# A change to a kernel

A Trainium2 kernel in Tile for eight cores. Each change is traced through the code before it is run; then its result is given, and at the end why.

## The inputs

From the reference program:

~~~python
D_MODEL = 1024
BATCH = 1
SEQ = 256
DEPTH = 1
PLE_DIM = 256
HEAD_DIM = 64
NSA_HEADS = 8
NSA_KV_GROUPS = 2
NSA_GROUP_SIZE = NSA_HEADS // NSA_KV_GROUPS
NSA_CMP_LEN = 32
NSA_CMP_STRIDE = 16
NSA_SLC_BLOCK = 64
NSA_SLC_TOPK = 16
NSA_LOCAL_BLOCKS = 2
NSA_WINDOW = 512
DSA_HEADS = 8
IDX_HEADS = 8
IDX_DIM = 32
DSA_TOPK_MAX = 256
Q_BLOCK = 128
REL_BUCKETS = 32
REL_MAX_EXACT = 16
REL_MAX_DIST = 128
N_EXPERTS = 32
TOP_K = 4
D_FF = 1024
SWIGLU_LIMIT = 7.0
SWIGLU_ALPHA = 1.702
MOE_ROWS = 256
EPS = 1e-6
NEG_INF = -1e30
NSA_W = NSA_HEADS * HEAD_DIM
DSA_W = DSA_HEADS * HEAD_DIM
IN_SPLITS = (NSA_W, 6 * NSA_KV_GROUPS * HEAD_DIM, 3 * NSA_HEADS, DSA_W, DSA_W, DSA_W,
             IDX_HEADS * IDX_DIM, IDX_DIM, IDX_HEADS, D_MODEL, D_MODEL)
D_IN = sum(IN_SPLITS)
kernel_name = "hybrid_nsa_dsa_moe_block"
~~~

The reference program's inputs, by name, type and shape, before any split over the cores:

~~~text
x: bfloat16 [1, 256, 1024]
p: bfloat16 [1, 1, 256, 256]
w_in: bfloat16 [1, 1024, 5184]
g_mix: bfloat16 [1, 1024]
g_q_nsa: bfloat16 [1, 64]
g_k_nsa: bfloat16 [1, 64]
g_q_dsa: bfloat16 [1, 64]
g_k_dsa: bfloat16 [1, 64]
pe_ck: bfloat16 [1, 32, 64]
w_ck1: bfloat16 [1, 32, 64, 64]
w_ck2: bfloat16 [1, 64, 64]
pe_cv: bfloat16 [1, 32, 64]
w_cv1: bfloat16 [1, 32, 64, 64]
w_cv2: bfloat16 [1, 64, 64]
w_branch_a: bfloat16 [1, 512, 1024]
w_branch_b: bfloat16 [1, 512, 1024]
w_out: bfloat16 [1, 1024, 1024]
rel_bias: bfloat16 [32, 16]
g_ffn: bfloat16 [1, 1024]
w_router: bfloat16 [1, 1024, 32]
b_router: bfloat16 [1, 32]
w_e1: bfloat16 [1, 32, 1024, 2048]
b_e1: bfloat16 [1, 32, 2048]
w_e2: bfloat16 [1, 32, 1024, 1024]
b_e2: bfloat16 [1, 32, 1024]
g_ple: bfloat16 [1, 1024]
w_ple: bfloat16 [1, 256, 1024]
w_ple_gate: bfloat16 [1, 1024, 1024]
~~~

## The kernel

This version passes the check below. Parts that the changes do not touch are left out, as marked.

~~~python
import math
import numpy as np
import ml_dtypes
from concourse import mybir
import concourse.bass as bass
BF = mybir.dt.bfloat16
F32 = mybir.dt.float32
HF = mybir.dt.float16
I32 = mybir.dt.int32
ALU = mybir.AluOpType
ACTF = mybir.ActivationFunctionType
AX = mybir.AxisListType
A8 = ("core_a", "core_b", "hbm")
GROUPS = [list(range(8))]
NEG = -1e30
CAP = 64
EPS = 1e-6
# ... lines 18 to 29 left out
def dump(tc, name, ap):
    pass
def _constants():
# ... lines 33 to 37 left out
    oh = np.zeros((33, 512), np.float32)
    oh[bucket, np.arange(512)] = (n >= 0)
    oh[32] = np.where(n < 0, NEG, 0.0)
    iota = np.broadcast_to(np.arange(1, CAP + 1, dtype=np.float32), (128, CAP))
    return iota.astype(ml_dtypes.bfloat16), oh.astype(ml_dtypes.bfloat16)
def kernel(tc, ins, outs):
    nc = tc.nc
    V, S, G, T = nc.vector, nc.scalar, nc.gpsimd, nc.tensor
    out = outs[0]
    pid = nc.partition_id()
    grp = pid // 4
    iota_np, oh_np = _constants()
    iota_d = nc.inline_tensor(iota_np, name="k_iota")
    oh_d = nc.inline_tensor(oh_np, name="k_oh")
# ... lines 52 to 66 stand in the diff
        nc.scalar.dma_start(out=x_sb[:, 1, :], in_=xin[:, 1, :])
        vrow = kp.tile([32, 128], BF, name="vrow")
        V.memset(vrow[:], 0.0)
        nc.scalar.dma_start(out=vrow[0:8, :], in_=ins["g_mix"][0].rearrange("(k p) -> k p", p=128))
        gmx = kp.tile([128, 8], F32, name="gmx")
        vecT = kp.tile([128, 32], F32, name="vecT")
        ones = kp.tile([128, 128], BF, name="ones")
        zero = kp.tile([128, 480], BF, name="zero")
        ident = kp.tile([128, 128], BF, name="ident")
        flip = kp.tile([128, 128], BF, name="flip")
        upper = kp.tile([128, 128], BF, name="upper")
        identh = kp.tile([128, 128], HF, name="identh")
        onesf = kp.tile([128, 128], F32, name="onesf")
        iota = kp.tile([128, CAP], BF, name="iota")
        V.memset(ones[:], 1.0)
        V.memset(zero[:], 0.0)
        V.memset(onesf[:], 1.0)
        def select(dst, src, n, sign, cm, base, op, fill):
            G.affine_select(out=dst, in_=src, pattern=[[sign, n]], compare_op=op, fill=fill, base=base,
                            channel_multiplier=cm)
        select(ident[:], ones[:], 128, -1, 1, 0, ALU.is_equal, 0.0)
        bd = kp.tile([128, 4], F32, name="bd")
        sel32 = kp.tile([128, 32], BF, name="sel32")
        rep32 = kp.tile([32, 4, 32], F32, name="rep32")
        band = kp.tile([32, 224], BF, name="band")
# ... lines 92 to 102 left out
        sc = kp.tile([128, 8], F32, name="sc")
# ... lines 104 to 108 left out
        gq = vecT[:, 24:25]
        gk = vecT[:, 25:26]
# ... lines 111 to 113 left out
        def load_chunk(pool, c):
            if c == 12:
                t = pool.tile([128, 8, 1024], BF, name="wch")
                src = ins["w_ple_gate"][0].rearrange("(k p) c -> p k c", p=128)
            elif c % 3 == 2:
                t = pool.tile([128, 8, 1024], BF, name="wch")
                src = ins["w_e2"][0, c // 3].rearrange("(k p) d -> p k d", p=128)
            else:
                h = c % 3
                t = pool.tile([128, 4, 2048], BF, name="wch")
                src = ins["w_e1"][0, c // 3].rearrange("(k p) f -> p k f", p=128)[:, 4 * h:4 * h + 4]
            part = t.shape[1] // 4
            for q in range(4):
                d = nc.sync.dma_start(out=t[:, q * part:(q + 1) * part], in_=src[:, q * part:(q + 1) * part])
                if len(stream) >= 3:
                    tc.add_manual_dep(d.ins, stream[-3].ins.name,
# ... lines 130 to 135 left out
        p1 = ph1b.__enter__()
        p1b = p1
        ph1a = tc.tile_pool(name="ph1a", bufs=1, side="right")
        p1 = ph1a.__enter__()
        with tc.tile_pool(name="ps1", bufs=1, space=bass.MemoryType.PSUM) as pp:
            def ps_tr(shape, name, dt=HF):
                return pp.tile(shape, dt, name=name, tag="tr", bufs=2)
            def ps_mm(shape, name):
                return pp.tile(shape, F32, name=name, tag="mm", bufs=4)
            def ps_acc(shape, name):
                return pp.tile(shape, F32, name=name, tag="acc", bufs=2)
            def allgather(dst, src):
                with tc.collective(replica_groups=GROUPS, shared_outs=[dst], sems=1) as cc:
                    (recv,) = cc.sems
                    inc = cc.remote_dma_broadcast_einops(dst, src, remote_sem=recv, repeat="R p f -> S p R f")
                    cc.wait_inc(recv, inc, acquire=[dst])
            win = ins["w_in"][0].rearrange("(k p) c -> p k c", p=128)
            wIk = p1.tile([128, 8, 40], BF, name="wIk")
            wIq = p1.tile([128, 8, 256], BF, name="wIq")
            wA = p1.tile([128, 8, 512], BF, name="wA")
            wC = p1.tile([128, 8, 2, 64], BF, name="wC")
            wG = p1.tile([128, 8, 2, 128], BF, name="wG")
            wg3 = p1.tile([128, 8, 3], BF, name="wg3")
            nc.sync.dma_start(out=wIk[:], in_=win[:, :, 3096:3136])
            nc.sync.dma_start(out=wIq[:], in_=win[:, :, 2840:3096])
            oh = p1.tile([33, 512], BF, name="oh")
            rb = p1.tile([33, 2], BF, name="rb")
            V.memset(rb[:], 1.0)
            nc.gpsimd.dma_start(out=rb[0:32, 0:1], in_=ins["rel_bias"][:, bass.ds(pid, 1)])
            nc.gpsimd.dma_start(out=rb[0:32, 1:2], in_=ins["rel_bias"][:, bass.ds(pid + 8, 1)])
            nc.gpsimd.dma_start(out=oh[:], in_=oh_d[:, :])
            nc.gpsimd.dma_start(out=vrow[8:16, :], in_=ins["g_ffn"][0].rearrange("(k p) -> k p", p=128))
            nc.gpsimd.dma_start(out=vrow[16:24, :], in_=ins["g_ple"][0].rearrange("(k p) -> k p", p=128))
            nc.gpsimd.dma_start(out=vrow[24:25, 0:64], in_=ins["g_q_nsa"][0:1, :])
            nc.gpsimd.dma_start(out=vrow[24:25, 64:128], in_=ins["g_q_dsa"][0:1, :])
# ... lines 171 to 199 stand in the diff
            nc.sync.dma_start(out=wO[:], in_=ins["w_out"][0].rearrange("(k p) c -> p k c", p=128))
            wR = p1b.tile([128, 32], BF, name="wR")
            bR = p1b.tile([128, 32], BF, name="bR")
            pt = kp.tile([32, 256], BF, name="pt")
            for c in range(4):
                load_chunk(wmp, c)
            def warm(n, lhs, rhs):
                w = ps_acc([128, 512], "warm")
                for _ in range(n):
                    T.matmul(w[:, :rhs.shape[-1]], lhs, rhs, start=True, stop=True)
            hT = p1.tile([128, 8, 256], HF, name="hT")
            xT = p1.tile([128, 8, 256], BF, name="xT")
            sqj = p1.tile([128, 1024], BF, name="sqj")
            ssx = p1.tile([128, 2], F32, name="ssx")
            msx = p1.tile([128, 2], F32, name="msx")
            rsx = p1.tile([128, 2], F32, name="rsx")
            hrs = p1.tile([128, 2], F32, name="hrs")
            wk = p1.tile([128, 8, 32], F32, name="wk")
            wkh = p1.tile([128, 8, 4, 32], HF, name="wkh")
            wkl = p1.tile([128, 8, 4, 32], HF, name="wkl")
            ho = p1.tile([128, 8, 32], F32, name="ho")
            hoh = p1.tile([128, 8, 32], HF, name="hoh")
            hol = p1.tile([128, 8, 32], HF, name="hol")
            ikh = p1.tile([128, 256], HF, name="ikh")
            ikl = p1.tile([128, 256], HF, name="ikl")
            iq = p1.tile([128, 2, 4, 32], F32, name="iq")
            iqh = p1.tile([128, 2, 4, 32], HF, name="iqh")
            iql = p1.tile([128, 2, 4, 32], HF, name="iql")
            iw = p1.tile([32, 8], F32, name="iw")
            iwm = p1.tile([128, 2, 4], F32, name="iwm")
            iws = p1.tile([128, 2], F32, name="iws")
            selw32 = p1.tile([128, 2, 32], F32, name="selw32")
            rl = p1.tile([128, 2, 256], F32, name="rl")
            rdg = p1.tile([128, 2, 128], F32, name="rdg")
            rbc = p1.tile([128, 256], F32, name="rbc")
# ... lines 235 to 240 stand in the diff
                warm(8, ones[:], zero[:])
                gps = ps_tr([128, 8], "gps", BF)
                T.transpose(gps[:], vrow[0:8, :], ident[0:8, 0:8])
                V.tensor_copy(gmx[:], gps[:])
                V.tensor_copy(rep32[:], ident[0:32, 0:32].unsqueeze(1).to_broadcast([32, 4, 32]))
                for z in range(4):
                    r = slice(32 * z, 32 * z + 32)
                    V.tensor_copy(sel32[r, :], ident[r, r])
                xq = [pp.tile([128, 4, 256], BF, name=f"xq{q}", tag="mm", bufs=4) for q in range(2)]
# ... lines 250 to 255 stand in the diff
                S.copy(wkh[:], wk4)
                V.tensor_tensor(ho[:], xT[:, :, bass.ds(pid * 32, 32)], gb8, ALU.mult)
                V.tensor_copy(hoh[:], ho[:])
                V.tensor_tensor(hol[:], ho[:], hoh[:], ALU.subtract)
                V.tensor_tensor(wkl[:], wk4, wkh[:], ALU.subtract)
                for i in range(2):
                    S.activation(sqj[:], x_sb[:, i, :], ACTF.Square, accum_out=ssx[:, i:i + 1])
                iqps = ps_mm([128, 2, 32], "iqps")
                for b in range(2):
                    for n, hh in enumerate((hoh, hol)):
                        for k in range(8):
                            T.matmul(iqps[:, b, :], wIq[:, k, b * 128:(b + 1) * 128], hh[:, k, :],
                                     start=(n == 0 and k == 0), stop=(n == 1 and k == 7))
                ikps = ps_mm([128, 256], "ikps")
                for k in range(8):
                    T.matmul(ikps[:], wkh[:, k].rearrange("p a b -> p (a b)"), xT[:, k, :], start=(k == 0), stop=False)
                V.tensor_tensor(iq[:], iqps[:].unsqueeze(2).to_broadcast([128, 2, 4, 32]),
                                bd[:].unsqueeze(1).unsqueeze(3).to_broadcast([128, 2, 4, 32]), ALU.mult)
                V.tensor_copy(iqh[:], iq[:])
# ... lines 275 to 293 stand in the diff
                for i in range(2):
                    T.matmul(rbc_ps[:, i * 128:(i + 1) * 128], onesf[:], rdg[:, i, :], start=True, stop=True)
                sps0 = ps_mm([128, 256], "sidx0")
                sps1 = ps_mm([128, 256], "sidx1")
                for b, sp in ((0, sps0), (1, sps1)):
                    for n, (l, r) in enumerate(((iqh, ikh), (iql, ikh), (iqh, ikl))):
                        T.matmul(sp[:], l[:, b].rearrange("p a b -> p (a b)"), r[:], start=(n == 0), stop=(n == 2))
                V.tensor_tensor(iwm[:], iwr[:], bd[:].unsqueeze(1).to_broadcast([128, 2, 4]), ALU.mult)
# ... lines 302 to 499 stand in the diff
            nc.gpsimd.dma_start(out=bR[:], in_=ins["b_router"][0:1, :].partition_broadcast(128))
            nc.gpsimd.dma_start(out=vecb[0:64, :], in_=ins["b_e1"][0].rearrange("e (k p) -> (e k) p", p=128))
            nc.gpsimd.dma_start(out=vecb[64:96, :], in_=ins["b_e2"][0].rearrange("e (k p) -> (e k) p", p=128))
            nc.gpsimd.dma_start(out=iota[:], in_=iota_d[:, :])
            nc.gpsimd.dma_start(out=pt[:], in_=ins["p"][0, 0])
            ph1a.__exit__(None, None, None)
            p1 = p1b
            wlp = late.__enter__()
            for c in range(4, 8):
                load_chunk(wlp, c)
            allgather(all_o[:], mine_o[:])
            bps_ = ps_tr([128, 96], "bps", BF)
            T.transpose(bps_[:], vecb[:], ident[0:96, 0:96])
            V.tensor_copy(bT[:], bps_[:])
            warm(24, identh[:], mine_o[:])
            bps = []
            for j, wt in enumerate((wBa, wBb)):
                ps = ps_mm([128, 256], f"br{j}")
                bps.append(ps)
                for r in range(8):
                    T.matmul(ps[:], wt[:, r, :], all_o[:, r, :], start=(r == 0), stop=(r == 7))
            mrg = p1.tile([128, 2, 256], F32, name="mrg")
            for j in range(2):
                V.scalar_tensor_tensor(mrg[:, j, :], tg[:, j, :], 1.0, bps[j][:], ALU.add, ALU.mult)
            mine_m = kp.tile([128, 256], HF, name="mine_m")
# ... lines 525 to 592 left out
            for i in range(2):
# ... lines 594 to 600 left out
                V.scalar_tensor_tensor(em[:, i, :], ex[:, i, :], 1.0, msk[:, i, :], ALU.mult, ALU.mult,
                                       accum_out=es[:, i:i + 1])
# ... lines 603 to 622 left out
        with tc.tile_pool(name="ph2", bufs=2) as p2:
# ... lines 624 to 626 left out
            with tc.tile_pool(name="ps2", bufs=1, space=bass.MemoryType.PSUM) as pq:
                yT = [pq.tile([128, 2, 256], F32, name=f"yT{b}") for b in range(4)]
                def gather(e):
                    ps = pq.tile([128, 8, CAP], F32, name=f"xg{e}", tag="ab"[e % 2])
# ... lines 631 to 636 left out
                for e in range(4):
# ... lines 638 to 645 left out
                    for k in range(8):
                        for h in range(2):
                            for f in range(8):
                                c0 = h * 1024 + f * 128
# ... lines 650 to 664 left out
                    def bias(c0):
# ... lines 666 to 692 left out
                for b in range(4):
                    dst = yb[:, b // 2, :, 2 * (b % 2):2 * (b % 2) + 2, :].rearrange("p s d t -> p d s t")
                    src = yT[b][:].rearrange("p d (s t) -> p d s t", s=8)
# ... lines 696 to 700 left out
            for hf in range(2):
                ybv = yb[:, hf].rearrange("p s d t -> p s (d t)")
                yov = yown[:, hf].rearrange("p d t -> p (d t)")
                with tc.collective(replica_groups=GROUPS, shared_outs=[yov], shared_ins=[ybv], sems=1) as cc:
                    (recv,) = cc.sems
                    inc = cc.remote_dma_broadcast_einops(yov, ybv, remote_sem=recv, reduce="R p S f -> S p f", op=ALU.add)
                    cc.wait_inc(recv, inc, acquire=[yov], acquire_for_writing=[ybv])
            with tc.tile_pool(name="ps3", bufs=1, space=bass.MemoryType.PSUM) as pr3:
# ... lines 709 to 742 left out
                oT = p2.tile([128, 8, 32], BF, name="oTf", bufs=1)
# ... lines 744 to 757 left out
~~~

## The check

Each version is built for the chip and then run in the instruction-level simulator with its race detector on. The run must end, and the outputs must be finite and agree with the reference within bounds. A version can fail by a data race, a semaphore race, a deadlock, NaN or inf, wrong values, a read of memory that it has not written, or a refusal by the build. The simulator fills memory that was never written with NaN and refuses most reads of bytes that still belong to an earlier tile. Tile gives a tile its slot at its first write; tiles of one tag take their slots in the order in which the code first writes them, while other ready work may be reordered; a deadlock over slots is found when the kernel is built.

## Change 1, to the kernel above

~~~diff
--- before.py
+++ after.py
@@ -52,15 +52,28 @@
     u_d = nc.dram_tensor("k_u", [2, 512], BF)
     with tc.tile_pool(name="keep", bufs=1) as kp, \
          tc.tile_pool(name="wmain", bufs=4) as wmp:
-        def rsqrt(dst, src, pool, shape, tag):
+        def rsqrt_steps(dst, src, pool, shape, tag):
             y = pool.tile(shape, F32, name=f"rsq_y_{tag}", bufs=1)
             a = pool.tile(shape, F32, name=f"rsq_a_{tag}", bufs=1)
-            V.tensor_scalar(a[:].bitcast(I32), src.bitcast(I32), 1, None, ALU.arith_shift_right)
-            V.tensor_scalar(y[:].bitcast(I32), a[:].bitcast(I32), -1.0, float(0x5F3759DF), ALU.mult, ALU.add)
-            for it in range(2):
-                V.tensor_tensor(a[:], y[:], y[:], ALU.mult)
-                V.scalar_tensor_tensor(a[:], a[:], -0.5, src, ALU.mult, ALU.mult)
-                V.scalar_tensor_tensor(dst if it == 1 else y[:], a[:], 1.5, y[:], ALU.add, ALU.mult)
+            steps = [
+                lambda: V.tensor_scalar(a[:].bitcast(I32), src.bitcast(I32), 1, None, ALU.arith_shift_right),
+                lambda: V.tensor_scalar(y[:].bitcast(I32), a[:].bitcast(I32), -1.0, float(0x5F3759DF), ALU.mult, ALU.add),
+            ]
+            for o in (y[:], dst):
+                steps += [
+                    lambda: V.tensor_tensor(a[:], y[:], y[:], ALU.mult),
+                    lambda: V.scalar_tensor_tensor(a[:], a[:], -0.5, src, ALU.mult, ALU.mult),
+                    lambda o=o: V.scalar_tensor_tensor(o, a[:], 1.5, y[:], ALU.add, ALU.mult),
+                ]
+            return steps
+        def rsqrt(*args):
+            for st in rsqrt_steps(*args):
+                st()
+        def interleave(*seqs):
+            for n in range(max(len(q) for q in seqs)):
+                for q in seqs:
+                    if n < len(q):
+                        q[n]()
         x_sb = kp.tile([128, 2, 1024], BF, name="x_sb")
         xin = ins["x"][0].rearrange("(i p) d -> p i d", p=128)
         nc.sync.dma_start(out=x_sb[:, 0, :], in_=xin[:, 0, :])
@@ -171,29 +184,28 @@
             nc.gpsimd.dma_start(out=vrow[25:26, 0:64], in_=ins["g_k_nsa"][0:1, :])
             nc.gpsimd.dma_start(out=vrow[25:26, 64:128], in_=ins["g_k_dsa"][0:1, :])
             nc.gpsimd.dma_start(out=vrow[26:27, :], in_=ins["g_ffn"][0:1, bass.ds(pid * 128, 128)])
-            col = 0
-            for base, dyn in ((0, pid), (1304, pid), (512 + 256, grp), (1816, pid), (512 + 512, grp),
-                              (512 + 384, grp), (512 + 640, grp), (2328, pid)):
-                nc.sync.dma_start(out=wA[:, :, col:col + 64], in_=win[:, :, bass.ds(base + dyn * 64, 64)])
-                col += 64
-            for j in range(2):
-                nc.sync.dma_start(out=wC[:, :, j, :], in_=win[:, :, bass.ds(512 + 128 * j + grp * 64, 64)])
             wck = p1.tile([128, 2, 16, 64], BF, name="wck")
             wc2 = p1.tile([64, 2, 64], BF, name="wc2")
             pe = p1.tile([16, 2, 2, 64], BF, name="pe")
+            def load_a(cols):
+                for col, base, dyn in cols:
+                    nc.sync.dma_start(out=wA[:, :, col:col + 64], in_=win[:, :, bass.ds(base + dyn * 64, 64)])
+            for j in range(2):
+                nc.sync.dma_start(out=wC[:, :, j, :], in_=win[:, :, bass.ds(512 + 128 * j + grp * 64, 64)])
+            load_a(((0, 0, pid), (64, 1304, pid), (128, 512 + 256, grp), (192, 1816, pid), (256, 512 + 512, grp)))
             for j, nm in ((0, "ck"), (1, "cv")):
                 for h in range(2):
                     nc.sync.dma_start(out=wck[64 * h:64 * h + 64, j],
                                       in_=ins["w_%s1" % nm][0, 16 * h:16 * h + 16].rearrange("l d e -> d l e"))
+                nc.gpsimd.dma_start(out=pe[:, j], in_=ins["pe_%s" % nm][0].rearrange("(h l) d -> l h d", h=2))
+            load_a(((320, 512 + 384, grp), (384, 512 + 640, grp), (448, 2328, pid)))
+            for j, nm in ((0, "ck"), (1, "cv")):
                 nc.gpsimd.dma_start(out=wc2[:, j, :], in_=ins["w_%s2" % nm][0])
-                nc.gpsimd.dma_start(out=pe[:, j], in_=ins["pe_%s" % nm][0].rearrange("(h l) d -> l h d", h=2))
             nc.gpsimd.dma_start(out=wg3[:], in_=win[:, :, bass.ds(1280 + pid * 3, 3)])
             for j in range(2):
                 nc.sync.dma_start(out=wG[:, :, j, :], in_=win[:, :, bass.ds(3136 + 1024 * j + pid * 128, 128)])
             wBa = p1b.tile([128, 8, 128], BF, name="wBa")
             wBb = p1b.tile([128, 8, 128], BF, name="wBb")
-            G.memset(wBa[64:128], 0.0)
-            G.memset(wBb[0:64], 0.0)
             nc.sync.dma_start(out=wBa[0:64], in_=ins["w_branch_a"][0].rearrange("(r d) c -> d r c", d=64))
             nc.sync.dma_start(out=wBb[64:128], in_=ins["w_branch_b"][0].rearrange("(r d) c -> d r c", d=64))
             wO = p1b.tile([128, 8, 128], BF, name="wO")
@@ -235,6 +247,51 @@
             acc = p1.tile([32, 256], F32, name="acc")
             gb8 = gmx[:].unsqueeze(2).to_broadcast([128, 8, 32])
             wk4 = wk[:].unsqueeze(2).to_broadcast([128, 8, 4, 32])
+            m8 = p1.tile([32, 8], F32, name="m8")
+            mine_p = kp.tile([32, 256], BF, name="mine_p")
+            pens = p1b.tile([32, 8, 256], BF, name="pens")
+            u_sb = p1.tile([2, 512], BF, name="u_sb")
+            toep = p1.tile([128, 2, 384], BF, name="toep")
+            wCd = p1.tile([128, 8, 2, 2, 64], BF, name="wCd")
+            Z = p1.tile([128, 2, 16, 16], HF, name="Z")
+            vS = p1.tile([128, 2, 128], HF, name="vS")
+            vW = p1.tile([128, 2, 128], HF, name="vW")
+            vD = p1.tile([128, 2, 128], HF, name="vD")
+            vC = p1.tile([128, 128], HF, name="vC")
+            kS = p1.tile([128, 256], HF, name="kS")
+            kW = p1.tile([128, 256], HF, name="kW")
+            kD = p1.tile([128, 256], HF, name="kD")
+            kC = p1.tile([128, 16], HF, name="kC")
+            Pc = p1.tile([128, 2, 128], HF, name="Pc")
+            P = p1.tile([128, 2, 3, 256], HF, name="P")
+            sq = p1.tile([128, 2, 5, 64], F32, name="sq")
+            ssq = p1.tile([128, 2, 5], F32, name="ssq")
+            rq = p1.tile([128, 2, 5], F32, name="rq")
+            qn = p1.tile([128, 2, 5, 64], HF, name="qn")
+            gt3 = p1.tile([128, 2, 3], F32, name="gt3")
+            qT = p1.tile([128, 256], HF, name="qT")
+            hd = p1.tile([64, 2, 15], HF, name="hd")
+            pc = p1.tile([64, 2], F32, name="pc")
+            hu = p1.tile([64, 2, 15], F32, name="hu")
+            ht = p1.tile([64, 2, 15], F32, name="ht")
+            kcf = p1.tile([15, 64], F32, name="kcf")
+            kcq = p1.tile([15, 64], F32, name="kcq")
+            kcs = p1.tile([15, 1], F32, name="kcs")
+            kcr = p1.tile([15, 1], F32, name="kcr")
+            kcn = p1.tile([15, 64], HF, name="kcn")
+            tg = p1b.tile([128, 2, 256], HF, name="tg")
+            tgf = p1.tile([128, 2, 256], F32, name="tgf")
+            sums = p1.tile([128, 2, 4], F32, name="sums")
+            gts = p1.tile([128, 2, 4], F32, name="gts")
+            mx = p1.tile([128, 2, 4], F32, name="mx")
+            rs = p1.tile([128, 2, 4], F32, name="rs")
+            mine_o = kp.tile([128, 256], HF, name="mine_o")
+            V.memset(gts[:], 1.0)
+            G.tensor_copy(wCd[:], wC[:].unsqueeze(3).to_broadcast([128, 8, 2, 2, 64]))
+            for t in (kS, kW, kD, kC, Pc, vS, vW, vD, vC):
+                G.memset(t[:], 0.0)
+            G.memset(wBa[64:128], 0.0)
+            G.memset(wBb[0:64], 0.0)
             EN = mybir.EngineType
             with tc.manual_schedule(engines={EN.PE, EN.DVE, EN.Activation}):
                 S.activation(iws[0:1, 0:1], ones[0:1, 0:1], ACTF.Exp)
@@ -250,6 +307,9 @@
                 for i in range(2):
                     for k in range(8):
                         T.transpose(xq[k // 4][:, k % 4, i * 128:(i + 1) * 128], x_sb[:, i, k * 128:(k + 1) * 128], ident[:])
+                warm(9, ones[:], zero[:])
+                V.tensor_copy(identh[:], ident[:])
+                V.tensor_copy(band[:, 96:128], ident[0:32, 0:32])
                 V.tensor_tensor(wk[:], wIk[:, :, 0:32], gb8, ALU.mult)
                 S.copy(xT[:, 0:4, :], xq[0][:])
                 V.tensor_copy(xT[:, 4:8, :], xq[1][:])
@@ -275,19 +335,30 @@
                 V.tensor_tensor(iql[:], iq[:], iqh[:], ALU.subtract)
                 for k in range(8):
                     T.matmul(ikps[:], wkl[:, k].rearrange("p a b -> p (a b)"), xT[:, k, :], start=False, stop=(k == 7))
-                iwps = ps_mm([32, 8], "iwps")
+                iwps = ps_tr([32, 8], "iwps", F32)
                 for n, hh in enumerate((hoh, hol)):
                     for k in range(8):
                         T.matmul(iwps[:], hh[:, k, :], wIk[:, k, 32:40], start=(n == 0 and k == 0), stop=(n == 1 and k == 7))
+                u_ps = ps_tr([2, 512], "u_ps", F32)
+                T.matmul(u_ps[:], rb[:], oh[:], start=True, stop=True)
                 V.tensor_scalar(msx[:], ssx[:], 1.0 / 1024, EPS, ALU.mult, ALU.add)
-                rsqrt(rsx[:], msx[:], p1, [128, 2], "x")
+                def ht_step(k):
+                    return lambda: V.tensor_scalar(hT[:, k, :], xT[:, k, :], gmx[:, k:k + 1], None, ALU.mult)
+                interleave(rsqrt_steps(rsx[:], msx[:], p1, [128, 2], "x"), [ht_step(k) for k in range(4)])
+                for k in range(4, 8):
+                    S.activation(hT[:, k, :], xT[:, k, :], ACTF.Copy, scale=gmx[:, k:k + 1])
+                for i in range(2):
+                    V.tensor_scalar(rdg[:, i, :], ident[:], rsx[:, i:i + 1], None, ALU.mult)
                 V.tensor_scalar(hrs[:], rsx[:], 0.5, None, ALU.mult)
-                for i in range(2):
-                    V.tensor_scalar(rdg[:, i, :], ident[:], rsx[:, i:i + 1], None, ALU.mult)
                 S.copy(ikh[:], ikps[:])
                 V.tensor_tensor(ikl[:], ikps[:], ikh[:], ALU.subtract)
                 S.copy(iw[:], iwps[:])
-                iwr = ps_mm([128, 2, 4], "iwr")
+                S.copy(u_sb[:], u_ps[:])
+                nc.gpsimd.dma_start(out=u_d[:, :], in_=u_sb[:])
+                for h in range(2):
+                    ud = u_d[:, :]
+                    nc.gpsimd.dma_start(out=toep[:, h, :], in_=bass.AP(ud.tensor, h * 512, [[1, 128], [1, 384]]))
+                iwr = ps_tr([128, 2, 4], "iwr", F32)
                 T.matmul(iwr[:].rearrange("p a b -> p (a b)"), rep32[:].rearrange("p a b -> p (a b)"), iw[:],
                          start=True, stop=True)
                 rbc_ps = ps_mm([128, 256], "rbc_ps")
@@ -302,198 +373,214 @@
                 V.tensor_reduce(iws[:], iwm[:], AX.X, ALU.add)
                 for b in range(2):
                     V.tensor_scalar(selw32[:, b, :], sel32[:], iws[:, b:b + 1], None, ALU.mult)
-                S.copy(rbc[:], rbc_ps[:])
                 S.activation(rl[:, 0, :], sps0[:], ACTF.Relu)
                 V.tensor_scalar(rl[:, 1, :], sps1[:], 0.0, None, ALU.max)
+                S.copy(rbc[:], rbc_ps[:])
                 accp = ps_mm([32, 256], "accp")
                 for b in range(2):
                     T.matmul(accp[:], selw32[:, b, :], rl[:, b, :], start=(b == 0), stop=(b == 1))
-                for k in range(4):
-                    V.tensor_scalar(hT[:, k, :], xT[:, k, :], gmx[:, k:k + 1], None, ALU.mult)
                 V.tensor_tensor(acc[:], accp[:], rbc[0:32, :], ALU.mult)
                 V.tensor_tensor(acc[:], acc[:], cau[:, bass.ds(224 - pid * 32, 256)], ALU.add)
-                for k in range(4, 8):
-                    S.activation(hT[:, k, :], xT[:, k, :], ACTF.Copy, scale=gmx[:, k:k + 1])
-                V.tensor_copy(identh[:], ident[:])
-                V.tensor_copy(band[:, 96:128], ident[0:32, 0:32])
-            m8 = p1.tile([32, 8], F32, name="m8")
-            for it in range(8):
-                V.max(m8[:], acc[:])
-                V.match_replace(acc[:], m8[:], acc[:], -3e38)
-            mine_p = kp.tile([32, 256], BF, name="mine_p")
-            V.tensor_scalar(mine_p[:], acc[:], -2e38, NEG, ALU.is_gt, ALU.mult)
-            pens = p1b.tile([32, 8, 256], BF, name="pens")
+                def max_step():
+                    V.max(m8[:], acc[:])
+                def rep_step():
+                    V.match_replace(acc[:], m8[:], acc[:], -3e38)
+                topk = [max_step, rep_step] * 8
+                pps = ps_tr([128, 2, 16], "pps", BF)
+                for j in range(2):
+                    T.transpose(pps[:, j, :], pe[:, j].rearrange("l h d -> l (h d)"), ident[0:16, 0:16])
+                rv = rbc[:].rearrange("p (c l) -> p l c", l=16)
+                cps = []
+                for j in range(2):
+                    ps = ps_mm([128, 256], f"c_ps{j}")
+                    cps.append(ps)
+                    for k in range(8):
+                        T.matmul(ps[:], wCd[:, k, j].rearrange("p a b -> p (a b)"), hT[:, k, :], start=(k == 0), stop=(k == 7))
+                aps = []
+                for i in range(2):
+                    ps = ps_mm([128, 320], f"a_ps{i}")
+                    aps.append(ps)
+                    for k in range(8):
+                        T.matmul(ps[:], hT[:, k, i * 128:(i + 1) * 128], wA[:, k, 0:320], start=(k == 0), stop=(k == 7))
+                    S.activation(sq[:, i].rearrange("p a b -> p (a b)"), ps[:], ACTF.Square)
+                for j in range(2):
+                    zv = cps[j][:].rearrange("p (c l) -> p l c", l=16)
+                    interleave(topk[4 * j:4 * j + 4],
+                               [lambda: V.tensor_tensor(Z[0:64, j, :, 0:15], zv[0:64, :, 0:15], rv[0:64, :, 0:15], ALU.mult),
+                                lambda: V.tensor_tensor(Z[64:128, j, :, 0:15], zv[64:128, :, 1:16], rv[64:128, :, 1:16], ALU.mult),
+                                lambda: V.tensor_copy(Z[:, j, :, 15], pps[:, j, :])])
+                vps = ps_tr([128, 32], "vps", BF)
+                T.transpose(vps[:], vrow[:], ident[0:32, 0:32])
+                V.tensor_copy(vecT[:], vps[:])
+                V.tensor_scalar(sc[:, 0:1], gq, 0.125, None, ALU.mult)
+                V.tensor_scalar(sc[:, 2:4], msx[:], EPS, None, ALU.mult)
+                hps = []
+                for j in range(2):
+                    ps = ps_tr([64, 16], f"h_ps{j}", F32)
+                    hps.append(ps)
+                    for l in range(16):
+                        T.matmul(ps[:], wck[:, j, l, :], Z[:, j, l, :], start=(l == 0), stop=(l == 15))
+                V.tensor_reduce(ssq[:, 0], sq[:, 0], AX.X, ALU.add)
+                V.tensor_scalar(ssq[:, 0], ssq[:, 0], 1.0 / 64, sc[:, 2:3], ALU.mult, ALU.add)
+                topk[8]()
+                V.tensor_reduce(ssq[:, 1], sq[:, 1], AX.X, ALU.add)
+                V.tensor_scalar(ssq[:, 1], ssq[:, 1], 1.0 / 64, sc[:, 3:4], ALU.mult, ALU.add)
+                vps_ = []
+                for i in range(2):
+                    ps = ps_mm([128, 192], f"v_ps{i}")
+                    vps_.append(ps)
+                    for k in range(8):
+                        T.matmul(ps[:], hT[:, k, i * 128:(i + 1) * 128], wA[:, k, 320:512], start=(k == 0), stop=(k == 7))
+                cmp1 = []
+                for j in range(2):
+                    cmp1 += [lambda j=j: V.tensor_copy(pc[:, j:j + 1], hps[j][:, 15:16]),
+                             lambda j=j: V.tensor_scalar(hu[:, j], hps[j][:, 0:15], pc[:, j:j + 1], None, ALU.add)]
+                cmp1 += [lambda j=j: V.scalar_tensor_tensor(hd[:, j], ht[:, j], 1.0, hu[:, j], ALU.add, ALU.mult)
+                         for j in range(2)]
+                rqs = rsqrt_steps(rq[:], ssq[:], p1, [128, 2, 5], "q")
+                tk = topk[9:]
+                interleave(rqs[0:6], tk[0:6], cmp1[0:4])
+                for j in range(2):
+                    S.activation(ht[:, j], hu[:, j], ACTF.Tanh, scale=0.5)
+                interleave(rqs[6:8], tk[6:7], cmp1[4:6])
+                V.tensor_scalar(mine_p[:], acc[:], -2e38, NEG, ALU.is_gt, ALU.mult)
+                kc_ps = ps_tr([15, 2, 64], "kc_ps", F32)
+                for j in range(2):
+                    T.matmul(kc_ps[:, j, :], hd[:, j], wc2[:, j, :], start=True, stop=True)
+                for i in range(2):
+                    V.tensor_tensor(qn[:, i], aps[i][:].rearrange("p (a b) -> p a b", a=5),
+                                    rq[:, i].unsqueeze(2).to_broadcast([128, 5, 64]), ALU.mult)
+                V.tensor_scalar(kcf[:], kc_ps[:, 0, :], 0.5, None, ALU.mult)
+                S.mul(vC[0:15, 0:64], kc_ps[:, 1, :], 0.5)
+                qps = ps_tr([128, 3, 256], "qps")
+                for i in range(2):
+                    cs = slice(i * 128, (i + 1) * 128)
+                    flat = qn[:, i].rearrange("p a b -> p (a b)")
+                    T.transpose(qps[:, 0, cs], flat[:, 0:128], identh[:])
+                    T.transpose(qps[:, 1, cs], flat[:, 128:256], identh[:])
+                    T.transpose(qps[0:64, 2, cs], flat[:, 256:320], identh[:])
+                V.scalar_tensor_tensor(kcq[:], kcf[:], 1.0, kcf[:], ALU.mult, ALU.mult, accum_out=kcs[:])
+                V.tensor_scalar(kcs[:], kcs[:], 1.0 / 64, EPS, ALU.mult, ALU.add)
+                rks = rsqrt_steps(kcr[:], kcs[:], p1, [15, 1], "kc")
+                rks[0]()
+                rks[1]()
+                V.tensor_scalar(qT[:], qps[:, 0, :], sc[:, 0:1], None, ALU.mult)
+                S.activation(kS[0:64, :], qps[0:64, 1, :], ACTF.Copy, scale=gk[0:64])
+                S.activation(kW[0:64, :], qps[0:64, 2, :], ACTF.Copy, scale=gk[0:64])
+                S.activation(kD[64:128, :], qps[64:128, 1, :], ACTF.Copy, scale=gk[64:128])
+                gtp = ps_mm([128, 2, 4], "gtp")
+                for i in range(2):
+                    for k in range(8):
+                        T.matmul(gtp[:, i, 0:3], hT[:, k, i * 128:(i + 1) * 128], wg3[:, k, :], start=(k == 0), stop=(k == 7))
+                for i in range(2):
+                    S.activation(gt3[:, i, :], gtp[:, i, 0:3], ACTF.Tanh, scale=hrs[:, i:i + 1])
+                for i in range(2):
+                    for n, (vt, c0) in enumerate(((vS, 0), (vW, 0), (vD, 64))):
+                        if n < 2:
+                            S.activation(vt[:, i, c0:c0 + 64], vps_[i][:, 64 * n:64 * n + 64], ACTF.Copy, scale=rsx[:, i:i + 1])
+                def scores(ps, i, kt, hh, n, bias, pen=False):
+                    T.matmul(ps, flip[:], bias, start=True, stop=False)
+                    if pen:
+                        for r in range(4):
+                            T.matmul(ps, band[:, 96 - 32 * r:224 - 32 * r], pens[:, 4 * i + r, :n], start=False, stop=False)
+                    T.matmul(ps, qT[:, i * 128:(i + 1) * 128], kt[:, :n], start=False, stop=True)
+                def soft(ps, i, b, dst):
+                    S.activation(dst, ps, ACTF.Exp, bias=mx[:, i, b:b + 1], accum_out=sums[:, i, b:b + 1])
+                def norm(i, b, dst):
+                    V.tensor_scalar(dst, dst, rs[:, i, b:b + 1], gts[:, i, b:b + 1], ALU.mult, ALU.mult)
+                nks = (128, 256)
+                spw = []
+                for i in range(2):
+                    nk, off = nks[i], 128 * (1 - i)
+                    sp = ps_mm([128, 2, nk], f"sw{i}")
+                    spw.append(sp)
+                    for b, kt in ((0, kS), (1, kW)):
+                        scores(sp[:, b, :], i, kt, 0, nk, toep[:, 0, off:off + nk])
+                for i in range(2):
+                    for st in rks[2 + 2 * i:4 + 2 * i]:
+                        st()
+                    V.tensor_reduce(mx[:, i, 0:2], spw[i][:], AX.X, ALU.max, negate=True)
+                    for b in range(2):
+                        soft(spw[i][:, b, :], i, b, P[:, i, b, :nks[i]])
+                for st in rks[6:8]:
+                    st()
+                V.tensor_scalar(kcn[:], kcf[:], kcr[:], None, ALU.mult)
+                kcps = ps_tr([64, 16], "kcps")
+                T.transpose(kcps[:, 0:15], kcn[:], identh[0:15, 0:15])
+                V.tensor_scalar(gts[:, :, 0:3], gt3[:], 0.5, 0.5, ALU.mult, ALU.add)
+                V.memset(gts[0:31, 0, 2:3], 0.0)
+                V.tensor_scalar(kC[0:64, 0:15], kcps[:, 0:15], gk[0:64], None, ALU.mult)
+                V.reciprocal(rs[:, 0, 0:2], sums[:, 0, 0:2])
+                for b in range(2):
+                    norm(0, b, P[:, 0, b, :128])
+                spc = ps_mm([128, 2, 16], "spc")
+                for i in range(2):
+                    st = 159 - 128 * i
+                    scores(spc[:, i, 0:15], i, kC, 0, 15, toep[:, 0, st:st + 16 * 14 + 1:16])
+                V.tensor_reduce(mx[:, :, 2:3].rearrange("p a b -> p (a b)"), spc[:, :, 0:15], AX.X, ALU.max, negate=True)
+                for i in range(2):
+                    soft(spc[:, i, 0:15], i, 2, Pc[:, i, 0:15])
+                V.reciprocal(rs[:, 1, 0:2], sums[:, 1, 0:2])
+                for b in range(2):
+                    norm(1, b, P[:, 1, b, :])
+                V.reciprocal(rs[:, :, 2], sums[:, :, 2])
+                for i in range(2):
+                    norm(i, 2, Pc[:, i, 0:15])
+                spd = []
+                for i in range(2):
+                    nk, off = nks[i], 128 * (1 - i)
+                    sp = ps_mm([128, nk], f"sd{i}")
+                    spd.append(sp)
+                    scores(sp[:], i, kD, 1, nk, toep[:, 1, off:off + nk], pen=True)
+                for i in range(2):
+                    S.activation(vD[:, i, 64:128], vps_[i][:, 128:192], ACTF.Copy, scale=rsx[:, i:i + 1])
+                tps, PTs, oTs = [], [], []
+                for i in range(2):
+                    tp = ps_tr([128, 5 + 2 * i, 128], f"tp{i}")
+                    tps.append(tp)
+                    nb = i + 1
+                    for b in range(2):
+                        for kb in range(nb):
+                            T.transpose(tp[:, b * nb + kb, :], P[:, i, b, kb * 128:(kb + 1) * 128], identh[:])
+                    T.transpose(tp[:, 2 * nb, :], Pc[:, i, :], identh[:])
+                for i in range(2):
+                    n0 = 2 * (i + 1) + 1
+                    PT = p1.tile([128, 7, 128], HF, name=f"PT{i}")
+                    PTs.append(PT)
+                    S.copy(PT[:, :n0, :], tps[i][:, :n0, :])
+                    V.reduce_max(mx[:, i, 3:4], spd[i][:], AX.X, negate=True)
+                    soft(spd[i][:], i, 3, P[:, i, 2, :nks[i]])
+                for i in range(2):
+                    V.reciprocal(rs[:, i, 3:4], sums[:, i, 3:4])
+                    norm(i, 3, P[:, i, 2, :nks[i]])
+                for i in range(2):
+                    nb, n0 = i + 1, 2 * (i + 1) + 1
+                    oT = ps_acc([128, 128], f"oT{i}")
+                    oTs.append(oT)
+                    for b, vt in ((0, vS), (1, vW)):
+                        for kb in range(nb):
+                            T.matmul(oT[:], vt[:, kb, :], PTs[i][:, b * nb + kb, :], start=(b == 0 and kb == 0), stop=False)
+                    T.matmul(oT[:], vC[:], PTs[i][:, 2 * nb, :], start=False, stop=False)
+                for i in range(2):
+                    nb, n0 = i + 1, 2 * (i + 1) + 1
+                    for kb in range(nb):
+                        T.transpose(tps[i][:, n0 + kb, :], P[:, i, 2, kb * 128:(kb + 1) * 128], identh[:])
+                    V.tensor_copy(PTs[i][:, n0:n0 + nb, :], tps[i][:, n0:n0 + nb, :])
+                for i in range(2):
+                    nb, n0 = i + 1, 2 * (i + 1) + 1
+                    for kb in range(nb):
+                        T.matmul(oTs[i][:], vD[:, kb, :], PTs[i][:, n0 + kb, :], start=False, stop=(kb == nb - 1))
+                    if i == 0:
+                        S.copy(mine_o[:, 0:128], oTs[i][:])
+                    else:
+                        V.tensor_copy(mine_o[:, 128:256], oTs[i][:])
+                for j in range(2):
+                    ps = ps_mm([128, 256], f"g_ps{j}")
+                    for k in range(8):
+                        T.matmul(ps[:], wG[:, k, j, :], hT[:, k, :], start=(k == 0), stop=(k == 7))
+                    V.tensor_tensor(tgf[:, j, :], ps[:], rbc[:], ALU.mult)
+                    S.activation(tg[:, j, :], tgf[:, j, :], ACTF.Tanh, scale=0.5)
             allgather(pens[:], mine_p[:])
-            vps = ps_tr([128, 32], "vps", BF)
-            T.transpose(vps[:], vrow[:], ident[0:32, 0:32])
-            V.tensor_copy(vecT[:], vps[:])
-            u_ps = ps_mm([2, 512], "u_ps")
-            T.matmul(u_ps[:], rb[:], oh[:], start=True, stop=True)
-            u_sb = p1.tile([2, 512], BF, name="u_sb")
-            V.tensor_copy(u_sb[:], u_ps[:])
-            nc.scalar.dma_start(out=u_d[:, :], in_=u_sb[:])
-            toep = p1.tile([128, 2, 384], BF, name="toep")
-            for h in range(2):
-                ud = u_d[:, :]
-                nc.scalar.dma_start(out=toep[:, h, :],
-                                    in_=bass.AP(ud.tensor, h * 512, [[1, 128], [1, 384]]))
-            vS = p1.tile([128, 2, 128], HF, name="vS")
-            vW = p1.tile([128, 2, 128], HF, name="vW")
-            vD = p1.tile([128, 2, 128], HF, name="vD")
-            vC = p1.tile([128, 128], HF, name="vC")
-            for t in (vS, vW, vD, vC):
-                G.memset(t[:], 0.0)
-            kS = p1.tile([128, 256], HF, name="kS")
-            kW = p1.tile([128, 256], HF, name="kW")
-            kD = p1.tile([128, 256], HF, name="kD")
-            kC = p1.tile([128, 16], HF, name="kC")
-            for t in (kS, kW, kD, kC):
-                G.memset(t[:], 0.0)
-            sq = p1.tile([128, 2, 5, 64], F32, name="sq")
-            ssq = p1.tile([128, 2, 5], F32, name="ssq")
-            rq = p1.tile([128, 2, 5], F32, name="rq")
-            qn = p1.tile([128, 2, 5, 64], HF, name="qn")
-            gt3 = p1.tile([128, 2, 3], F32, name="gt3")
-            V.tensor_scalar(sc[:, 0:1], gq, 0.125, None, ALU.mult)
-            V.tensor_scalar(sc[:, 2:4], msx[:], EPS, None, ALU.mult)
-            aps = []
-            for i in range(2):
-                qs = slice(i * 128, (i + 1) * 128)
-                ps = ps_mm([128, 512], f"a_ps{i}")
-                aps.append(ps)
-                for k in range(8):
-                    T.matmul(ps[:], hT[:, k, qs], wA[:, k, :], start=(k == 0), stop=(k == 7))
-                S.activation(sq[:, i].rearrange("p a b -> p (a b)"), ps[:, 0:320], ACTF.Square)
-                S.activation(vS[:, i, 0:64], ps[:, 320:384], ACTF.Copy, scale=rsx[:, i:i + 1])
-                S.activation(vW[:, i, 0:64], ps[:, 384:448], ACTF.Copy, scale=rsx[:, i:i + 1])
-                S.activation(vD[:, i, 64:128], ps[:, 448:512], ACTF.Copy, scale=rsx[:, i:i + 1])
-                V.tensor_reduce(ssq[:, i], sq[:, i], AX.X, ALU.add)
-                V.tensor_scalar(ssq[:, i], ssq[:, i], 1.0 / 64, sc[:, 2 + i:3 + i], ALU.mult, ALU.add)
-            rsqrt(rq[:], ssq[:], p1, [128, 2, 5], "q")
-            qps = ps_tr([128, 3, 256], "qps")
-            for i in range(2):
-                V.tensor_tensor(qn[:, i], aps[i][:, 0:320].rearrange("p (a b) -> p a b", a=5),
-                                rq[:, i].unsqueeze(2).to_broadcast([128, 5, 64]), ALU.mult)
-            for i in range(2):
-                cs = slice(i * 128, (i + 1) * 128)
-                flat = qn[:, i].rearrange("p a b -> p (a b)")
-                T.transpose(qps[:, 0, cs], flat[:, 0:128], identh[:])
-                T.transpose(qps[:, 1, cs], flat[:, 128:256], identh[:])
-                T.transpose(qps[0:64, 2, cs], flat[:, 256:320], identh[:])
-            qT = p1.tile([128, 256], HF, name="qT")
-            V.tensor_scalar(qT[:], qps[:, 0, :], sc[:, 0:1], None, ALU.mult)
-            S.activation(kS[0:64, :], qps[0:64, 1, :], ACTF.Copy, scale=gk[0:64])
-            S.activation(kD[64:128, :], qps[64:128, 1, :], ACTF.Copy, scale=gk[64:128])
-            S.activation(kW[0:64, :], qps[0:64, 2, :], ACTF.Copy, scale=gk[0:64])
-            for i in range(2):
-                ps = ps_mm([128, 4], f"gt_ps{i}")
-                for k in range(8):
-                    T.matmul(ps[:, 0:3], hT[:, k, i * 128:(i + 1) * 128], wg3[:, k, :], start=(k == 0), stop=(k == 7))
-                S.activation(gt3[:, i, :], ps[:, 0:3], ACTF.Tanh, scale=hrs[:, i:i + 1])
-            pps = ps_tr([128, 2, 16], "pps", BF)
-            Z = p1.tile([128, 2, 16, 16], HF, name="Z")
-            wCd = p1.tile([128, 8, 2, 2, 64], BF, name="wCd")
-            G.tensor_copy(wCd[:], wC[:].unsqueeze(3).to_broadcast([128, 8, 2, 2, 64]))
-            for j in range(2):
-                T.transpose(pps[:, j, :], pe[:, j].rearrange("l h d -> l (h d)"), ident[0:16, 0:16])
-                V.tensor_copy(Z[:, j, :, 15], pps[:, j, :])
-            rv = rbc[:].rearrange("p (c l) -> p l c", l=16)
-            for j in range(2):
-                ps = ps_mm([128, 256], f"c_ps{j}")
-                for k in range(8):
-                    T.matmul(ps[:], wCd[:, k, j].rearrange("p a b -> p (a b)"), hT[:, k, :],
-                             start=(k == 0), stop=(k == 7))
-                zv = ps[:].rearrange("p (c l) -> p l c", l=16)
-                V.tensor_tensor(Z[0:64, j, :, 0:15], zv[0:64, :, 0:15], rv[0:64, :, 0:15], ALU.mult)
-                V.tensor_tensor(Z[64:128, j, :, 0:15], zv[64:128, :, 1:16], rv[64:128, :, 1:16], ALU.mult)
-            hd = p1.tile([64, 2, 16], HF, name="hd")
-            for j in range(2):
-                ps = ps_mm([64, 16], f"h_ps{j}")
-                for l in range(16):
-                    T.matmul(ps[:], wck[:, j, l, :], Z[:, j, l, :], start=(l == 0), stop=(l == 15))
-                pc = p1.tile([64, 1], F32, name=f"pc{j}")
-                hu = p1.tile([64, 15], F32, name=f"hu{j}")
-                ht = p1.tile([64, 15], F32, name=f"ht{j}")
-                V.tensor_copy(pc[:], ps[:, 15:16])
-                V.tensor_scalar(hu[:], ps[:, 0:15], pc[:], None, ALU.add)
-                S.activation(ht[:], hu[:], ACTF.Tanh, scale=0.5)
-                V.scalar_tensor_tensor(hd[:, j, 0:15], ht[:], 1.0, hu[:], ALU.add, ALU.mult)
-            kc_ps = ps_mm([15, 2, 64], "kc_ps")
-            for j in range(2):
-                T.matmul(kc_ps[:, j, :], hd[:, j, 0:15], wc2[:, j, :], start=True, stop=True)
-            kcf = p1.tile([15, 64], F32, name="kcf")
-            kcq = p1.tile([15, 64], F32, name="kcq")
-            kcs = p1.tile([15, 1], F32, name="kcs")
-            kcr = p1.tile([15, 1], F32, name="kcr")
-            kcn = p1.tile([15, 64], HF, name="kcn")
-            V.tensor_scalar(kcf[:], kc_ps[:, 0, :], 0.5, None, ALU.mult)
-            S.mul(vC[0:15, 0:64], kc_ps[:, 1, :], 0.5)
-            V.scalar_tensor_tensor(kcq[:], kcf[:], 1.0, kcf[:], ALU.mult, ALU.mult, accum_out=kcs[:])
-            V.tensor_scalar(kcs[:], kcs[:], 1.0 / 64, EPS, ALU.mult, ALU.add)
-            rsqrt(kcr[:], kcs[:], p1, [15, 1], "kc")
-            V.tensor_scalar(kcn[:], kcf[:], kcr[:], None, ALU.mult)
-            kcps = ps_tr([64, 16], "kcps")
-            T.transpose(kcps[:, 0:15], kcn[:], identh[0:15, 0:15])
-            V.tensor_scalar(kC[0:64, 0:15], kcps[:, 0:15], gk[0:64], None, ALU.mult)
-            dump(tc, "kC", kC)
-            dump(tc, "vC", vC)
-            tg = p1b.tile([128, 2, 256], HF, name="tg")
-            tgf = p1.tile([128, 2, 256], F32, name="tgf")
-            for j in range(2):
-                ps = ps_mm([128, 256], f"g_ps{j}")
-                for k in range(8):
-                    T.matmul(ps[:], wG[:, k, j, :], hT[:, k, :], start=(k == 0), stop=(k == 7))
-                V.tensor_tensor(tgf[:, j, :], ps[:], rbc[:], ALU.mult)
-                S.activation(tg[:, j, :], tgf[:, j, :], ACTF.Tanh, scale=0.5)
-            sums = p1.tile([128, 2, 4], F32, name="sums")
-            gts = p1.tile([128, 2, 4], F32, name="gts")
-            V.memset(gts[:], 1.0)
-            V.tensor_scalar(gts[:, :, 0:3], gt3[:], 0.5, 0.5, ALU.mult, ALU.add)
-            V.memset(gts[0:31, 0, 0:1], 0.0)
-            mx = p1.tile([128, 2, 4], F32, name="mx")
-            rs = p1.tile([128, 2, 4], F32, name="rs")
-            Pc = p1.tile([128, 2, 128], HF, name="Pc")
-            G.memset(Pc[:], 0.0)
-            P = p1.tile([128, 2, 3, 256], HF, name="P")
-            mine_o = kp.tile([128, 256], HF, name="mine_o")
-            for i in range(2):
-                nk = 128 * (i + 1)
-                off = 128 * (1 - i)
-                qs = slice(i * 128, (i + 1) * 128)
-                for b, (kt, hh) in enumerate(((kC, 0), (kS, 0), (kW, 0), (kD, 1))):
-                    sp = ps_mm([128, 256], f"s{i}{b}")
-                    n = 15 if b == 0 else nk
-                    if b == 0:
-                        st = 159 - 128 * i
-                        bias = toep[:, 0, st:st + 16 * 14 + 1:16]
-                    else:
-                        bias = toep[:, hh, off:off + nk]
-                    T.matmul(sp[:, :n], flip[:], bias, start=True, stop=False)
-                    if b == 3:
-                        for r in range(4):
-                            T.matmul(sp[:, :n], band[:, 96 - 32 * r:224 - 32 * r], pens[:, 4 * i + r, :nk],
-                                     start=False, stop=False)
-                    T.matmul(sp[:, :n], qT[:, qs], kt[:, :n], start=False, stop=True)
-                    V.reduce_max(mx[:, i, b:b + 1], sp[:, :n], AX.X, negate=True)
-                    dst = Pc[:, i, 0:15] if b == 0 else P[:, i, b - 1, :nk]
-                    S.activation(dst, sp[:, :n], ACTF.Exp, bias=mx[:, i, b:b + 1], accum_out=sums[:, i, b:b + 1])
-                    V.reciprocal(rs[:, i, b:b + 1], sums[:, i, b:b + 1])
-                    V.tensor_scalar(dst, dst, rs[:, i, b:b + 1], gts[:, i, b:b + 1], ALU.mult, ALU.mult)
-                blocks = [("c", Pc[:, i, :], vC[:])]
-                for b, vt in ((0, vS), (1, vW), (2, vD)):
-                    for kb in range(i + 1):
-                        blocks.append((b, P[:, i, b, kb * 128:(kb + 1) * 128], vt[:, kb, :]))
-                tp = ps_tr([128, 7, 128], f"tp{i}")
-                PT = p1.tile([128, 7, 128], HF, name=f"PT{i}")
-                for n, (_, blk, _) in enumerate(blocks):
-                    T.transpose(tp[:, n, :], blk, identh[:])
-                nb = len(blocks)
-                S.copy(PT[:, :nb // 2, :], tp[:, :nb // 2, :])
-                V.tensor_copy(PT[:, nb // 2:nb, :], tp[:, nb // 2:nb, :])
-                oT = ps_acc([128, 128], f"oT{i}")
-                for n, (_, _, vt) in enumerate(blocks):
-                    T.matmul(oT[:], vt, PT[:, n, :], start=(n == 0), stop=(n == nb - 1))
-                V.tensor_copy(mine_o[:, qs], oT[:])
             dump(tc, "mine_o", mine_o)
             all_o = p1b.tile([128, 8, 256], HF, name="all_o")
             nc.gpsimd.dma_start(out=wR[:], in_=ins["w_router"][0])
~~~

### Trace

**Step 1. Hunks in order.**
- Hunk 1: `rsqrt` becomes a list of eight lambdas, with `interleave` added. Scratch tiles `rsq_y_*` and `rsq_a_*` are unchanged.
- Hunk 2: reorders the loads of `wA`, `wC`, `wck`, `wc2`, `pe`. The `G.memset` calls of `wBa` and `wBb` leave.
- : declares tiles early (`m8`, `mine_p`, `pens`, `kS` to `kC`, `P`, `Pc`, `tg` and others), with the memsets of some of these and of `wBa`/`wBb`, and the copy into `wCd`.
- Hunk 4: adds `warm(9, ...)` on tag "acc" and moves the copies of `identh` and `band`.
- Hunk 5: `iwps`, `u_ps`, `iwr` go to tag "tr". The `toep` path moves to the gpsimd queue.
- Hunk 6: the whole of phase 1 goes under `tc.manual_schedule`. Branch order becomes kS, kW, kC, kD, and `allgather(pens[:], mine_p[:])` remains as a context line below the block.

**Step 2. Does the split `rsqrt` still compute the same?** The steps are shift, affine, then (square, stt, stt) twice. `for o in (y[:], dst)` binds `o=o`, so step 4 writes `y` and step 7 writes `dst`. The remaining lambdas use `y`, `a`, `src`, fixed per call. For "q" the calls run 0:6 then 6:8. For "kc" they run 0, 1, then [2:4], [4:6], [6:8]. All eight run in order, so nothing is lost.

**Step 3. Top-k count.** `topk = [max_step, rep_step] * 8` has 16 entries. j=0 runs 0..3, j=1 runs 4..7, `topk[8]()` runs one, `tk[0:6]` runs 9..14, `tk[6:7]` runs 15. The order is kept, and `mine_p` is written after entry 15.

**Step 4. Loads.** `load_a` writes columns 0, 64, 128, 192, 256 and then 320, 384, 448 with the same bases as the removed loop. `v_ps` takes `wA[:, k, 320:512]`, so its columns 0:64, 64:128, 128:192 are slc v, win v, dsa v, matching `vS`, `vW`, `vD`. The memsets of `wBa[64:128]` and `wBb[0:64]` cover partitions disjoint from the two DMAs. That closes.

**Step 5. Tag "tr", two slots.** The order is gps, iwps, u_ps, iwr, pps, vps, h_ps0, h_ps1, kc_ps, qps, kcps, tp0, tp1.
- First trips: u_ps needs gps freed by the `gmx` copy, and iwr needs iwps freed by `S.copy(iw[:], iwps[:])`, which stands before it.
- Middle: h_ps0 needs pps, last read by the j=1 Z copy. h_ps1 needs vps, freed by the `vecT` copy. Both stand earlier on VectorE.
- Last: tp0 needs qps, read by `qT`, `kS`, `kW`, `kD`. tp1 needs kcps, read by the `kC` write. Both are earlier.

The largest tile is `u_ps` at 512 × 4 = 2048 bytes, one bank.

**Step 6. Tag "mm", four slots.** The order is xq0, xq1, iqps, ikps, rbc_ps, sidx0, sidx1, accp, c_ps0, c_ps1, a_ps0, a_ps1, v_ps0, v_ps1, gtp, sw0, sw1, spc, sd0, sd1, g_ps0, g_ps1. v_ps0 and v_ps1 take the slots of c_ps, freed by the Z products. gtp and sw0 take those of a_ps, freed by the `qn` products. sw1 takes gtp's after the `gt3` Tanh, and spc takes sw0's after its `soft`. sd0 and sd1 take sw1's and spc's. All these readers precede the needing write, so no slot cycle appears. `sw1` is 2 × 256 × 4 = 2048 bytes, one bank.

**Step 7. Open PSUM groups.** `oT0` and `oT1` stay open together, but as two tiles of tag "acc" they lie in different banks. The PSUM page of the Trainium skill makes a `first_mm` clear only its own bank, so neither clears the other. The late transposes go to tp0 index 3 (of 5) and tp1 indices 5 and 6 (of 7), within bounds.

**Step 8. Who writes `pens` before its first read?** The reader is in the block:
`T.matmul(ps, band[:, 96 - 32 * r:224 - 32 * r], pens[:, 4 * i + r, :n], start=False, stop=False)`, reached by `scores(sp[:], i, kD, 1, nk, toep[:, 1, off:off + nk], pen=True)`.
For i=0, r=0 it reads `pens[:, 0, :128]`. For i=0, r=3 it reads `pens[:, 3, :128]`, and for i=1, r=3 it reads `pens[:, 7, :256]`.
Writers: hunk 3 only declares `pens = p1b.tile([32, 8, 256], BF, name="pens")`. The memset loop there names kS, kW, kD, kC, Pc, vS, vW, vD, vC and not `pens`. Inside the block `mine_p` is written, but no allgather follows it. The sole writer printed is `allgather(pens[:], mine_p[:])`, which stands after the `g_ps` loop, outside the `with`.

**Step 9. Could the scheduler lift the allgather ahead of the reads?** Dependencies are tracked from accesses in traced order. With the reads traced first, the later collective write is a write after a read and must wait for them. So reordering cannot make the data arrive earlier; on the contrary, the order is fixed the wrong way round. Before the change, the allgather stood above the score loop. The eight matmuls over i and r therefore read bytes that no instruction has written, in a tile that has not had its first write. The bytes are NaN-filled or belong to an earlier tile. Whichever applies, the read itself is the fault.

**Step 10. Gates.** Before, index b=0 was kC and used `gts` column 0, fed by `gt3` column 0. Now `norm(0, b, P[:, 0, b, :128])` with b=0 is kS and `norm(i, 2, ...)` is kC. Yet `V.tensor_scalar(gts[:, :, 0:3], gt3[:], 0.5, 0.5, ...)` keeps column order, and `wg3` is loaded with the same three columns from `1280 + pid * 3`. The zeroed rows moved to `gts[0:31, 0, 2:3]`, the gates did not. So kS gets the compressed gate, kW the selected one and kC the window one. This is a second fault, giving finite wrong values, which shows only if the run reaches the outputs.

**Step 11. Remaining places.** `toep`: `u_sb` comes from `u_ps` before the gpsimd store to `u_d`, and the two loads follow it. `hd` is [64, 2, 15], and its uses `hd[:, j]` fit `kc_ps` of 15 rows. `gtp[:, i, 3]` is never read. No further fault.

**Step 12. Weighing.** The read of `pens` ahead of its only write is certain on every schedule and is met in the dsa scores, well before any output is compared. The permuted gates rank second. How the read is reported may vary: refusal at the read, NaN spreading from it, or the build stopping on a tile with no slot. The direct description is a read of memory never written, and that is the forecast.

Verdict before the run: it reads memory that it has not written, or goes out of bounds (chance of passing: 3 in 100).

### Result

The version read memory that it had not written, or went out of bounds.

~~~text
concourse.bass_interp.WorkerFailure: Worker process crashed during simulation: 1 (exit code 1), 2 (exit code 1), 3 (exit code 1), 4 (exit code 1), 5 (exit code 1), 6 (exit code 1), 7 (exit code 1), 8 (exit code 1)
Worker 1 raised RuntimeError: Attempt to read data for sbuf tensor pens_260 (id: 78) accessed memory that's uninitialized
(The other workers' errors are in this exception's `raised`, and on stderr.)
~~~

## Trying a fix

Steps 8 and 9: `pens_260` on all 8 workers is `pens`, read by the kD scores before its only writer. The allgather belongs after `mine_p`, between two manual blocks, since collectives are printed only outside them. Step 10's permuted gates are mended too.

~~~diff
--- before.py
+++ after.py
@@ -445,4 +445,6 @@
                 interleave(rqs[6:8], tk[6:7], cmp1[4:6])
                 V.tensor_scalar(mine_p[:], acc[:], -2e38, NEG, ALU.is_gt, ALU.mult)
+            allgather(pens[:], mine_p[:])
+            with tc.manual_schedule(engines={EN.PE, EN.DVE, EN.Activation}):
                 kc_ps = ps_tr([15, 2, 64], "kc_ps", F32)
                 for j in range(2):
@@ -508,5 +510,6 @@
                 kcps = ps_tr([64, 16], "kcps")
                 T.transpose(kcps[:, 0:15], kcn[:], identh[0:15, 0:15])
-                V.tensor_scalar(gts[:, :, 0:3], gt3[:], 0.5, 0.5, ALU.mult, ALU.add)
+                V.tensor_scalar(gts[:, :, 0:2], gt3[:, :, 1:3], 0.5, 0.5, ALU.mult, ALU.add)
+                V.tensor_scalar(gts[:, :, 2:3], gt3[:, :, 0:1], 0.5, 0.5, ALU.mult, ALU.add)
                 V.memset(gts[0:31, 0, 2:3], 0.0)
                 V.tensor_scalar(kC[0:64, 0:15], kcps[:, 0:15], gk[0:64], None, ALU.mult)
@@ -581,5 +584,4 @@
                     V.tensor_tensor(tgf[:, j, :], ps[:], rbc[:], ALU.mult)
                     S.activation(tg[:, j, :], tgf[:, j, :], ACTF.Tanh, scale=0.5)
-            allgather(pens[:], mine_p[:])
             dump(tc, "mine_o", mine_o)
             all_o = p1b.tile([128, 8, 256], HF, name="all_o")
~~~

The collective now fills all 8 slices of `pens` before the score matmuls are traced, so they wait for its count. No tile is added and the slot order stays. The gates now match kS, kW and kC, with the zeroed rows in column 2 after the write. The remaining risk is the second `tc.manual_schedule` block, a form not printed elsewhere, and any fault that the early stop hid. A pass is more likely than not. Chance of passing: 80 in 100.

The patched version passed the check.

The run confirms that gathering right after `mine_p`, before the scores, removes the stop; the patched version was not run on a chip. The patch cures the fault. The message printed for change 1 names `pens_260` for worker 1 only; for the other seven workers it prints exit codes. Tracing fills nothing: the patch puts the call ahead of the scores in program order, and at run time their reads of `pens` wait for its count. It gives up the single manual block, so the listed order is no longer fixed across the split. The gate hunk was not run alone, so its need is not proven by a run.

## Why change 1 failed

The deciding rule is that of `cc.wait_inc`: `acquire=[dst]` holds this core's later reads and writes of the gathered buffer. An access earlier in program order does not wait for that count. Before the change the call stood above the score loop, and that protected the reads. On a chip the matmuls would add to the scores whatever bytes lay in that SBUF, since nothing makes them wait for the gather.

For the gates, a column of `gts` must carry the gate of the branch that reads it, so when the branches are reordered the gates must follow them, as the patch does by permuting the columns of `gt3` that it reads.

The trace in hindsight. The forecast was right. Step 8 decided it by listing the writers of `pens`, and step 9 showed that reordering cannot rescue the read. Step 12 left open how the read would be reported; the message settles that as an uninitialized-memory error. Step 10's permuted gates do not show in the first run, which ends before any output is compared, and they were not run in isolation; the patched version does not have them. The slot orders in steps 5 and 6 agree with the patched version building.

To carry over. When a consumer of a gathered buffer is moved into an earlier block, check that the allgather which fills it moves ahead of it as well: `acquire=` holds only later accesses.
